# A change to a kernel

A Trainium2 kernel in raw Bass. Each change is traced through the code before it is run; then its result is given, and at the end why.

## The inputs

From the reference program:

~~~python
D_MODEL = 1024
BATCH = 1
SEQ = 1024
DEPTH = 1
DEC_BATCH = 8
DEC_SEQ = 1
PAST_LEN = 8192
PAGE_SIZE = 128
MIX_WIDTH = D_MODEL
HGRN_WIDTH = MIX_WIDTH // 2
HGRN_HEADS = 4
HGRN_DK = HGRN_WIDTH // HGRN_HEADS
HGRN_DV = HGRN_WIDTH // HGRN_HEADS
HGRN_CHUNK = 64
POOL_WIDTH = MIX_WIDTH - HGRN_WIDTH
POOL_WINDOWS = (2, 4, 8, 16)
POOL_GROUPS = len(POOL_WINDOWS)
POOL_GROUP_DIM = POOL_WIDTH // POOL_GROUPS
POOL_STATE = max(POOL_WINDOWS) - 1
IN_PROJ = 4 * HGRN_WIDTH + POOL_WIDTH
MEM_LEN = 256
X_HEADS = 4
X_HEAD_DIM = D_MODEL // X_HEADS
D_FF = -(-8 * D_MODEL // (3 * 256)) * 256
EPS = 1e-6
kernel_name = "hgrn2_pool_hybrid_decode_step"
_drawn_inputs = setup_inputs
def setup_inputs(seed: int = 0) -> dict:
    key = jax.random.key(seed)
    ks = jax.random.split(key, 24)
    f32 = jnp.float32
    nrm = lambda k, s, sc: jax.random.normal(k, s, f32) * sc
    gain = lambda k, s: 1.0 + 0.02 * jax.random.normal(k, s, f32)
    return {
        "x_prompt": nrm(ks[0], (BATCH, SEQ, D_MODEL), 1.0),
        "x_sample": nrm(ks[1], (DEC_BATCH, DEC_SEQ, D_MODEL), 1.0),
        "mem_prompt": nrm(ks[2], (BATCH, MEM_LEN, D_MODEL), 1.0),
        "state_hgrn": nrm(ks[3], (DEPTH, DEC_BATCH, HGRN_HEADS, HGRN_DK, HGRN_DV), 0.3),
        "state_pool": nrm(ks[4], (DEPTH, DEC_BATCH, POOL_STATE, POOL_WIDTH), 1.0),
        "cache_mem_k": nrm(ks[5], (DEPTH, DEC_BATCH, MEM_LEN, X_HEADS, X_HEAD_DIM), 1.0),
        "cache_mem_v": nrm(ks[6], (DEPTH, DEC_BATCH, MEM_LEN, X_HEADS, X_HEAD_DIM), 1.0),
        "g_mix": gain(ks[7], (DEPTH, D_MODEL)),
        "w_in": nrm(ks[8], (DEPTH, D_MODEL, IN_PROJ), D_MODEL ** -0.5),
        "hgrn_lb": nrm(ks[9], (DEPTH + 1, HGRN_WIDTH), 0.1),
        "hgrn_norm": gain(ks[10], (DEPTH, HGRN_WIDTH)),
        "pool_mix": nrm(ks[11], (DEPTH, POOL_GROUPS, POOL_GROUP_DIM, POOL_GROUP_DIM), POOL_GROUP_DIM ** -0.5),
        "pool_scale": gain(ks[12], (DEPTH, POOL_WIDTH)),
        "w_out": nrm(ks[13], (DEPTH, MIX_WIDTH, D_MODEL), MIX_WIDTH ** -0.5),
        "g_mem": gain(ks[14], (DEPTH, D_MODEL)),
        "w_mem_kv": nrm(ks[15], (DEPTH, D_MODEL, 2 * D_MODEL), D_MODEL ** -0.5),
        "g_cross": gain(ks[16], (DEPTH, D_MODEL)),
        "w_cq": nrm(ks[17], (DEPTH, D_MODEL, D_MODEL), D_MODEL ** -0.5),
        "w_co": nrm(ks[18], (DEPTH, D_MODEL, D_MODEL), D_MODEL ** -0.5),
        "g_ffn": gain(ks[19], (DEPTH, D_MODEL)),
        "w_ffn_in": nrm(ks[20], (DEPTH, D_MODEL, 2 * D_FF), D_MODEL ** -0.5),
        "w_ffn_out": nrm(ks[21], (DEPTH, D_FF, D_MODEL), D_FF ** -0.5),
        "g_final": gain(ks[22], (D_MODEL,)),
    }
def setup_inputs(seed=0):
    import zlib
    import numpy as np
    out = dict(_drawn_inputs(seed))
    spreads = {}
    factors = {'hgrn_norm': 8.0,
     'pool_scale': 5.286,
     'g_mem': 2.876,
     'g_cross': 8.0,
     'g_ffn': 4.561,
     'g_final': 2.816}
    for name, (base, spread) in spreads.items():
        noise = np.random.default_rng([zlib.crc32(name.encode()), seed]).standard_normal(out[name].shape)
        drawn = base * np.exp(spread * noise) if base else spread * noise
        out[name] = __import__('jax').numpy.asarray(drawn.astype(out[name].dtype))
    for name, factor in factors.items():
        out[name] = (out[name] * factor).astype(out[name].dtype)
    return out
~~~

## The kernel

This version passes the check below. Parts that the changes do not touch are left out, as marked.

~~~python
from contextlib import ExitStack
import numpy as np
import concourse.bass as bass
from concourse import mybir
from concourse.alu_op_type import AluOpType as ALU
ACT = mybir.ActivationFunctionType
F32 = mybir.dt.float32
F32R = mybir.dt.float32r
I32 = mybir.dt.int32
AX_X = mybir.AxisListType.X
P = 128
D = 1024
KB = D // P
TP = 1024
NS = 8
T = TP + NS
CH = 344
# ... lines 18 to 29 left out
GROUPS = ((0, 4), (4, 4), (8, 8), (16, 6))
# ... lines 31 to 34 left out
KP = KB // 2
# ... lines 36 to 49 left out
    n, done, scaled = 0, 4, 0
    for p in ph:
        p.first, p.done, p.scaled = n, done, scaled
# ... lines 53 to 56 left out
def hybrid_layer(nc, t):
    t = {name: ap[0] if name in PER_LAYER else ap for name, ap in t.items()}
    phases = make_phases()
    ph = {p.name: p for p in phases}
    after = {a.name: b for a, b in zip(phases, phases[1:])}
    after["in0"] = None
    TAIL = ph[f"in{FB - 1}"]
    with ExitStack() as ctx:
        def sem(name):
            return ctx.enter_context(nc.semaphore(name))
        base = 16512
        spot = [base]
        def put(name, shape, dt=F32, at=None):
            free = int(np.prod(shape[1:])) * 4
            off = spot[0] if at is None else at
            if at is None:
                spot[0] += (free + 31) // 32 * 32
            assert off + free <= 229344, (name, off + free)
            return nc.alloc_sbuf_tensor_at(name, list(shape), dt, offset=off)
# ... lines 76 to 83 left out
        ones = put("ones", [P, P])
# ... lines 85 to 96 left out
        eps = put("eps", [P, 1])
# ... lines 98 to 104 left out
        Z = T * 4
# ... lines 106 to 124 left out
        utok = put("utok", [32, W], at=r0 + 13 * Z)
        fs = put("fs", [P, H, NS], at=r1 + 14 * 2048 + 512)
        psums = put("psums", [P, H, NS], at=r1 + 14 * 2048 + 640)
        qz = put("qz", [P, H, NS, 32], at=r0 + 19 * Z)
        otok = put("otok", [P, P], at=r0 + 18 * Z)
        pmix = keep[:, :].rearrange("p (g c) -> p g c", g=H)
        r2 = r0 + 16 * Z
        sqacc = put("sqacc", [P, T], at=r2)
        xnew = put("xnew", [P, 2, CH], at=r2 + Z)
        xsq = put("xsq", [P, 2, CH], at=r2 + Z + 2 * CH * 4)
        qT = put("qT", [P, KB, T], at=r0)
        o_lo = put("o_lo", [P, KB, T], F32R, at=r0)
        o_hi = put("o_hi", [P, KB, T], F32R, at=r0 + 8 * Z)
        g2 = r0 + 8 * Z
        m_hi = put("m_hi", [P, KB, M], F32R, at=g2)
        m_lo = put("m_lo", [P, KB, M], F32R, at=g2 + 8192)
        mtok = put("mtok", [P, 2, D], at=g2 + 16384)
        memc = [put(f"memc{n}", [P, KB, P], at=(g2 + 24576, r2 + 32768)[n]) for n in range(2)]
        mjunk = put("mjunk", [P, D], at=g2 + 28672)
        kvT = put("kvT", [P, 16, M], at=r2)
        vnat = put("vnat", [P, 2, D], at=r2 + 16384)
# ... lines 146 to 153 left out
        kc = [put(f"kc{n}", [P, D], at=g2 + 24576 + n * 4096) for n in range(2)]
        v_at = (r2 + 38400, r2 + 8192)
        vc = [[put(f"vc{g}{s}", [P, D], at=v_at[g] + s * 4096) for s in range(2)] for g in range(2)]
# ... lines 157 to 162 left out
        qn = put("qn", [P, D], F32R, at=r2 + 24576 + 4096)
        sp_ = put("sp_", [NS * H, 2, P], at=r2 + 24576 + 12288)
        so = put("so", [P, D], at=r2)
        smask = keep[:, 0:256].rearrange("p (b c) -> p b c", b=NS)
        spT = keep[:, 256:320].rearrange("p (a c) -> p a c", a=2)
        spz = keep[:, 320:384].rearrange("p (a c) -> p a c", a=2)
        s_lo = put("s_lo", [P, KB, T], F32R, at=r0)
        s_hi = put("s_hi", [P, KB, T], F32R, at=r0 + 8 * Z)
# ... lines 171 to 177 stand in the diff
        xf = put("xf", [P, KB, T], at=r0 + 18 * Z)
        xsq2 = put("xsq2", [P, 2, CH], at=r2 + Z)
        raw7 = [put("raw_c", [P, 2, KB, P], at=g2), raw]
        wh7 = [w_hi[n // 2][:, KP * (n % 2):KP * (n % 2 + 1), :] for n in range(4)]
        wl7 = [w_lo[n // 2][:, KP * (n % 2):KP * (n % 2 + 1), :] for n in range(4)]
        for n in range(3):
            wh7.append(put(f"wh7_{n}", [P, KP, P], F32R, at=g2 + 8192 + n * 4096)[:, :, :])
            wl7.append(put(f"wl7_{n}", [P, KP, P], F32R, at=g2 + 10240 + n * 4096)[:, :, :])
        sum2, sum3 = (put(f"sum{2 + n}", [P, KP, P], at=w_lo_at[1] + 2048 * n)[:, :, :] for n in range(2))
        first2, first3 = (put(f"first{2 + n}", [P, KP, P], at=r2 + Z + 2048 * n)[:, :, :] for n in range(2))
        sum4 = put("sum4", [P, KP, P], at=g2 + 20480)
# ... lines 189 to 191 left out
        part_b = put("part_b", [P, 4, Q], at=r2 + Z)
        part = [part_a[:, n, :] for n in range(2)] + [part_b[:, n, :] for n in range(4)]
        sg = {0: (put("sg0_hi", [P, 4, T], F32R, at=r0 + 4 * Z), put("sg0_lo", [P, 4, T], F32R, at=r0)),
              4: (put("sg4_hi", [P, 4, T], F32R, at=r0 + 12 * Z), put("sg4_lo", [P, 4, T], F32R, at=r0 + 8 * Z)),
              8: (x_hi, x_lo), 16: (s_hi, s_lo)}
# ... lines 197 to 203 stand in the diff
        junk = put("junk", [P, D], at=r0 + 8 * Z + 2 * 4096)
        WARM = 7
        PARTS = ((0, 3), (3, 6), (6, 8))
        FIRST_CHUNKS = ((0, 0), (1, 0), (0, 1), (1, 1), (0, 2), (1, 2))
        pm = ctx.enter_context(nc.psum_tensor("pm", [P, 8, 512], F32))
        bank = [pm[:, b, :] for b in range(8)]
# ... lines 210 to 217 left out
        evac = sem("evac")
# ... lines 219 to 263 left out
        fs_made = sem("fs_made")
        new_made = sem("new_made")
        out_done = [sem(f"out_done{s}") for s in range(4)]
# ... lines 267 to 273 stand in the diff
        u_turned = sem("u_turned")
        utok_made = sem("utok_made")
        pool_step = sem("pool_step")
# ... lines 277 to 353 left out
        sg_in, SG_OLD = load_in[0:8], (48, 96, 96, 96, 96, 96, 96, 80)
        acc_made = sem("acc_made")
        gfin_in = sem("gfin_in")
# ... lines 357 to 362 stand in the diff
        block = ctx.enter_context(nc.Block())
        stores = [0]
        def stripe_src(p, j, s):
# ... lines 366 to 381 left out
            else:
                f0 = int(name[4:])
                fb = dict(GROUPS)[f0]
# ... lines 385 to 390 left out
        def raw_slot(p, i, s):
            if p.name == "kv":
                tile = KV_RAW[i][:, s, :, :]
                if KV_RAW[i] is raw:
                    return tile, raw_in[s], p.first * 8 + 16 * KV_COUNT[i]
                return tile, raw_b_in[s], 16 * KV_COUNT[i]
# ... lines 397 to 403 stand in the diff
            return (n // 3) * CH + (n % 3) * P, (P, P, CH - 2 * P)[n % 3]
        def first(i):
            return isinstance(i, int) and i == 0
# ... lines 407 to 423 left out
        def group_of(f):
            f0, fb = [g for g in GROUPS if g[0] <= f][-1]
            hi, lo = sg[f0]
            return hi[:, f - f0, :], lo[:, f - f0, :], sg_raw[f0][:, f - f0, :]
# ... lines 428 to 431 left out
        def _(sp):
            def load_stripe(p, i, s, wait=True):
# ... lines 434 to 439 left out
                kb = v.shape[1]
                src = v[:, :, bass.ds(i * step + (off + extra), P)]
# ... lines 442 to 444 left out
                else:
                    sp.dma_start(raw[:, s, 0:kb, :], src).then_inc(raw_in[s], 16)
            sp.dma_start(gains[:, 0, :], t["g_mix"].rearrange("(k p) -> p k", p=P),
                         allow_slow_non_contiguous=True).then_inc(gmix_in, 16)
            load_stripe(phases[0], 0, 0, False)
            load_stripe(phases[0], 0, 1, False)
            for n in range(9):
                c, (k0, k1) = n // 3, PARTS[n % 3]
                sp.dma_start(xc[:, c, k0:k1, :], t["x_cols"][c, :, k0:k1, :]).then_inc(x_in[n], 16)
# ... lines 454 to 474 left out
            def load_pair(i, par, s):
                sp.dma_start(raw7[par][:, s, :, :],
                             w_in7[:, :, bass.ds(lin(i, par, P, HEAD * P + s * FF), P)]).then_inc(raw7_in[par][s], 16)
            def store_row(f, par, row):
                sp.dma_start(t["s_rows"][:, bass.ds(f, 1), :].squeeze(1), row[:, :]).then_inc(row_out[par], 16)
# ... lines 480 to 533 left out
            for p in phases:
# ... lines 535 to 623 left out
                if p is phases[-1]:
                    sp.dma_start(gfin[:, :], t["g_final"].rearrange("(k p) -> p k", p=P),
                                 allow_slow_non_contiguous=True).then_inc(gfin_in, 16)
                if p is TAIL:
# ... lines 628 to 639 left out
                if p.name == "kv":
                    sp.wait_ge(evac, p.done + KB)
# ... lines 642 to 644 left out
                    for s in range(2):
                        load_values(0, s)
                    sp.wait_ge(kv_nat, 2)
                    sp.dma_start(t["mem_v"][0].rearrange("(a p) h d -> p a (h d)", p=P), vnat[:, :, :]).then_inc(stored, 16)
# ... lines 649 to 661 stand in the diff
        def nxt(p, i, s, last):
            if s == 0:
                return p, i, 1
            if not last:
# ... lines 666 to 676 left out
        def _(pool):
# ... lines 678 to 681 left out
            pool.memset(ones[:, :], 1.0).then_inc(setup, 1)
# ... lines 683 to 693 left out
            pool.memset(eps[:, :], EPS).then_inc(setup, 1)
            pool.memset(pad[:, :], 0.0).then_inc(sq_made, 2)
            for g, w in enumerate(POOLW):
# ... lines 697 to 705 left out
            def v_copy(i, s):
                p_ = 2 * i + s
                pool.wait_ge(evac, ph["gu"].done)
# ... lines 709 to 716 left out
            def sample_v():
                pool.memset(vdup[:, :, :], 0.0).then_inc(vd_made, 1)
                pool.memset(qz[:, :, :, :], 0.0).then_inc(qz_made, 1)
                pool.wait_ge(evac, ph["qfi"].done + 8 * NC)
# ... lines 721 to 725 left out
            def pooling(g):
# ... lines 727 to 731 left out
                if g == 0:
                    for n in range(4):
                        pool.wait_ge(new_out[n], NEW_STORES)
                    pool.wait_ge(os_done, 1)
                pool.wait_ge(evac, ph["gu"].done + NC * (g + 1))
                cur = u_[:, g, 0:TP]
                for l in range(g + 1):
# ... lines 739 to 741 left out
                    for a, b in ((sh, TP // 2), (TP // 2, TP)):
                        step(pool.tensor_tensor(dst[:, a:b], cur[:, a:b], cur[:, a - sh:b - sh], ALU.add))
# ... lines 744 to 748 left out
            def mixer_end():
                c0, c1 = slice(0, CH), slice(CH, 2 * CH)
# ... lines 751 to 758 left out
                for h in range(H):
                    pool.wait_ge(yhi2_made, h + 1)
                    pool.tensor_tensor(y_lo[:, h, c1], q_[:, h, c1], y_hi[:, h, c1].bitcast(F32),
                                       ALU.subtract).then_inc(ya_made, 1)
# ... lines 763 to 782 stand in the diff
                        n = nxt(p, i, s, last)
                        count = n[0].first + 2 * n[1] + n[2]
                        pool.wait_ge(lo_made, count)
# ... lines 786 to 791 left out
            def sample_values():
                pool.wait_ge(evac, p.done)
# ... lines 794 to 805 left out
            def squares(p, i, s, c):
                e = 6 * i + 3 * s + c
                at = 0 if p.name == "out" else 8 * NC
                slot = (3 * s + c) % 2
                pool.wait_ge(xsum, at + e + 1)
                pool.wait_ge(setup, 10)
                sq = (xsq if p.name == "out" else xsq2)[:, slot, :]
                xn = xnew[:, slot, :] if p.name == "out" else xf[:, bass.ds(2 * i + s, 1), c * CH:(c + 1) * CH].squeeze(1)
                pool.tensor_tensor(sq, xn, xn, ALU.mult).then_inc(sq_made, 1)
                pool.wait_ge(sq_made, at + e + 3)
                cc = sqacc[:, c * CH:(c + 1) * CH]
                pool.tensor_tensor(cc, cc, sq, ALU.add).then_inc(sq_added, 1)
                pool.wait_ge(sq_added, at + e + 1)
            def weight_sums(i, par):
# ... lines 820 to 836 left out
                pool.tensor_tensor(a21, a21, a22, ALU.add).then_inc(sums_made, 1)
# ... lines 838 to 856 left out
            for p in phases:
                if p.name == "out":
                    mixer_end()
                if p.name in ("out", "co"):
                    pool.wait_ge(evac, p.done + 1)
# ... lines 862 to 910 left out
        def _(act):
            def split_hi(p, i, s, free):
# ... lines 913 to 918 left out
                act.activation(w_hi[s][:, :, :], src, ACT.Copy).then_inc(hi_made, 1)
# ... lines 920 to 931 left out
            def x_square(n):
# ... lines 933 to 936 left out
                act.activation(junk[0:rows, :], xt[n][0:rows, :], ACT.Square, accum_out=ss[0:rows, n:n + 1]).then_inc(x_sq, 1)
            def x_round(n):
                c, (k0, k1) = n // 3, PARTS[n % 3]
                act.wait_ge(x_in[n], 16)
                act.activation(x_hi[:, k0:k1, c * CH:(c + 1) * CH], xc[:, c, k0:k1, :], ACT.Copy).then_inc(x_rounded, 1)
            def x_factors(c):
                act.wait_ge(x_sq, 4 * c + 3)
                r_ = rtok[:, 3 * c:3 * c + 3]
                act.activation(r_, ss[:, 3 * c:3 * c + 3], ACT.Ln, scale=1.0 / D, bias=eps[:, 0:1]).then_inc(x_sq, 1)
                act.wait_ge(x_sq, 4 * c + 4)
                act.activation(r_, r_, ACT.Exp, scale=-0.5).then_inc(r_made, 1)
# ... lines 948 to 969 left out
            def silu(h):
                act.wait_ge(evac, p.done + NC * (8 + h + 1))
                act.activation(q_[:, h, :], q_[:, h, :], ACT.Silu).then_inc(q_act, 1)
            for m in range(2, p.stripes):
# ... lines 974 to 977 left out
                if m == 5:
                    act.wait_ge(evac, p.done + 12)
                    act.activation(f_, f_, ACT.Sigmoid, scale=-1.0).then_inc(k_act, 1)
                    act.wait_ge(k_act, 1)
                    act.wait_ge(chain, 6)
                    for h in range(H):
                        act.activation(f_[:, h, :], f_[:, h, :], ACT.Copy, scale=omlb[:, h:h + 1]).then_inc(k_act, 1)
# ... lines 985 to 987 left out
            def gates(i, s):
                n = 2 * i + s
                act.preload_act_table_set(LN_EXP)
                act.activation(hg["lf"][:, :, :], f_[:, :, bass.ds(n * P, P)], ACT.Ln, scale=-1.0,
                               bias=1.0).then_inc(lf_made, 1)
# ... lines 993 to 1003 left out
                act.activation(hg["e2"][:, :, :], hg["d"][:, :, :], ACT.Exp, scale=-1.0).then_inc(exp_d, 1)
            def kv_read(i, s):
# ... lines 1006 to 1009 left out
                act.activation(hg["vt"][:, :, :], bank[4].rearrange("p (h c) -> p h c", h=H),
                               ACT.Copy).then_inc(kv_out, 1)
# ... lines 1012 to 1014 left out
            def cols(c):
                return slice(c * CH, T if c == 2 else (c + 1) * CH)
            def squares(c):
# ... lines 1018 to 1021 left out
                act.activation(i_[:, :, cols(c)], q_[:, :, cols(c)], ACT.Square).then_inc(osq_made, 1)
            def factors(c):
                for h in range(H):
                    act.wait_ge(osum, H * c + h + 1)
                    act.activation(i_[:, h, cols(c)], bank[OSUM_BANKS[c][h]][:, 0:CH], ACT.Ln, scale=1.0 / P,
                                   bias=eps[:, 0:1]).then_inc(rn_made, 1)
                act.wait_ge(rn_made, 5 * c + H)
                act.activation(i_[:, :, cols(c)], i_[:, :, cols(c)], ACT.Exp, scale=-0.5).then_inc(rn_made, 1)
            def u_rows(g):
                if g == 0:
                    for n in range(4):
                        act.wait_ge(new_out[n], NEW_STORES)
                act.wait_ge(u_turned, g + 1)
                act.activation(utok[0:23, g * P:(g + 1) * P], bank[4][0:23, 0:P], ACT.Copy).then_inc(utok_made, 1)
# ... lines 1036 to 1046 left out
            act.wait_ge(evac, p.done + 7 * NC)
            act.activation(g_[:, 0:3, :], g_[:, 0:3, :], ACT.Sigmoid).then_inc(g_act, 1)
            act.wait_ge(evac, p.done + 7 * NC + 2)
            act.activation(g_[:, 3, 0:2 * CH], g_[:, 3, 0:2 * CH], ACT.Sigmoid).then_inc(g_act, 1)
            def mixer_end():
                def round_a(c):
                    for h in range(H):
                        act.wait_ge(*((og_made, h + 1) if c == 0 else (og2_made, H * (c - 1) + h + 1)))
                        act.activation(y_hi[:, h, cols(c)], q_[:, h, cols(c)],
                                       ACT.Copy).then_inc(yhi_made if c == 0 else yhi2_made, 1)
                def round_b(c):
                    for g in range(H):
                        act.wait_ge(mixed, H * c + g + 1)
                        act.wait_ge(*((og_made, g + 1) if c == 0 else (og2_made, H * (c - 1) + g + 1)))
                        act.activation(y_hi[:, 4 + g, cols(c)], bank[MIX_BANKS[g]][:, 0:CH], ACT.Copy,
                                       scale=pscale[:, g:g + 1]).then_inc(yb_hi, 1)
                round_a(0)
                act.wait_ge(evac, ph["gu"].done + 8 * NC)
# ... lines 1065 to 1073 left out
            def norm_factors(n):
# ... lines 1075 to 1077 left out
                act.wait_ge(evac, ph["cq"].done if n == 1 else ph["in0"].done)
                act.activation(r3_, pm[:, 3:6, 0:CH], ACT.Ln, scale=1.0 / D, bias=eps[:, 0:1]).then_inc(rb_made, 1)
                act.wait_ge(rb_made, 2 * n)
                act.activation(r3_, r3_, ACT.Exp, scale=-0.5).then_inc(rb_made, 1)
# ... lines 1082 to 1088 left out
            def memory_in():
# ... lines 1090 to 1096 left out
                act.activation(rtok[:, 9:11], ss[:, 9:11], ACT.Ln, scale=1.0 / D, bias=eps[:, 0:1]).then_inc(mem_sq, 1)
                act.wait_ge(mem_sq, 3)
                act.activation(rtok[:, 9:11], rtok[:, 9:11], ACT.Exp, scale=-0.5).then_inc(mem_sq, 1)
            def q_block(n):
                if not first(n):
                    act.wait_ge(sc_done, n)
                act.wait_ge(evac, ph["kv"].done)
                act.activation(qs[:, :, :], qT[:, :, n * P:(n + 1) * P], ACT.Copy).then_inc(qs_made, 1)
            def exps(n):
# ... lines 1106 to 1108 left out
                for h in range(H):
                    last = act.activation(pr[:, h, :], wide(0)[:, h * XD:(h + 1) * XD], ACT.Exp, scale=SCALE,
                                          bias=nmax[:, h:h + 1], accum_out=den[:, h:h + 1])
                last.then_inc(ex_made, 1)
            def keys_values(p):
                act.wait_ge(qd_zero, 1)
                act.wait_ge(evac, ph["kv"].done)
# ... lines 1116 to 1118 left out
                for i in range(p.stripes // 2):
                    split_next(p, i, 0, False)
                    if i == 0:
                        act.wait_ge(qn_turned, 1)
                        act.activation(qn[:, :], wide(2)[:, :], ACT.Copy).then_inc(qn_hi, 1)
# ... lines 1124 to 1131 left out
            def natural(x):
                act.wait_ge(kv_turned, x + 1)
                act.activation(vnat[:, x, :], wide((2, 4)[x]), ACT.Copy).then_inc(kv_nat, 1)
            def attention():
                natural(0)
                natural(1)
                for n in range(PAIRS):
                    act.wait_ge(pt_done, n + 1)
                    act.wait_ge(pv_done, n + 1)
                    act.activation(prT[:, :, :], wide(2).rearrange("p (k c) -> p k c", k=KB), ACT.Copy).then_inc(pt_out, 1)
# ... lines 1142 to 1148 left out
            def silu_chunk(p, i, c, row):
                act.wait_ge(evac, p.done + 6 * i + c + 1)
                cc = row[:, c * CH:(c + 1) * CH]
                act.activation(cc, cc, ACT.Silu).then_inc(silu_made, 1)
            def token_hi(k):
                act.wait_ge(t_dve, OLD + 4 * (k // 4) + 4)
                act.wait_ge(mm_done, ph["in0"].done)
                act.activation(th[:, k, :], xf[:, k, :], ACT.Copy).then_inc(th_made, 1)
            def weight_hi(i, par, n):
# ... lines 1158 to 1165 left out
                act.activation(wh7[n], weight_part(i, par, n), ACT.Copy).then_inc(wh7_made, 1)
# ... lines 1167 to 1186 left out
            def seven(i, par):
                if late(i, par, 1):
                    weight_hi(i, par, 6)
                for c in range(2):
# ... lines 1191 to 1193 left out
                    act.activation(part[c], bank[c][:, 0:Q], ACT.Copy).then_inc(part_made, 1)
# ... lines 1195 to 1203 left out
            def group_hi(f):
                hi, _, row = group_of(f)
                act.wait_ge(sg_in[f % 8], SG_OLD[f % 8] + 16 * (f // 8 + 1))
                act.activation(hi, row, ACT.Copy).then_inc(sg_hi, 1)
# ... lines 1208 to 1217 left out
            def sample_softmax():
                act.wait_ge(ssm, 2)
                act.activation(sp_[:, :, :], bank[7][0:32, 0:M].rearrange("p (a c) -> p a c", a=2), ACT.Exp, scale=SCALE,
                               bias=sst[:, 1:2], accum_out=sst[:, 2:3]).then_inc(sex, 1)
            for p in phases[2:]:
# ... lines 1223 to 1227 left out
                elif p.name == "kv":
# ... lines 1229 to 1231 left out
                    for d in range(2):
                        rows = slice(64 * d, 64 * d + 64)
                        act.activation(so[rows, d * 512:(d + 1) * 512], bank[6 + d][rows, :], ACT.Copy).then_inc(so_out, 1)
# ... lines 1235 to 1240 left out
                elif p is TAIL:
# ... lines 1242 to 1244 left out
                            split_next(p, 0, 1, True)
                    for f in range(4):
                        group_hi(f)
# ... lines 1248 to 1263 stand in the diff
        def _(dve):
            dve.memset(ss[:, :], 1.0).then_inc(chain, 1)
            dve.memset(fac[:, 1:16], 0.0).then_inc(evac, 4)
# ... lines 1267 to 1269 left out
            for a in (0, 64):
                dve.tensor_tensor(sel[a:a + 64, :], ident[a:a + 64, a:a + NS], ident[a:a + 64, a + 32:a + 32 + NS],
                                  ALU.add).then_inc(sel_made, 1)
# ... lines 1273 to 1277 left out
            def x_rest(n):
                c, (k0, k1) = n // 3, PARTS[n % 3]
                at = slice(c * CH, (c + 1) * CH)
                dve.wait_ge(x_rounded, n + 1)
                dve.tensor_tensor(x_lo[:, k0:k1, at], xc[:, c, k0:k1, :], x_hi[:, k0:k1, at].bitcast(F32),
# ... lines 1283 to 1292 left out
            def first_evac(q):
                s, c = FIRST_CHUNKS[q]
                dve.wait_ge(*((rb_part, c + 1) if c < 2 else (rb_made, 1)))
                dve.wait_ge(mm_done, phases[0].done + q + 1)
                dve.tensor_tensor(proj[:, 4 + s, c * CH:(c + 1) * CH], bank[q][:, 0:CH], rb[:, c * CH:(c + 1) * CH],
                                  ALU.mult).then_inc(evac, 1)
# ... lines 1299 to 1304 left out
            def bounds_made():
                dve.wait_ge(r_made, 4)
                dve.tensor_tensor(lbw[:, 2, :], lbw[:, 0, :], lbw[:, 1, :], ALU.add).then_inc(chain, 1)
# ... lines 1308 to 1327 left out
            def plain_evac(p, i, s, c, dst):
                dve.wait_ge(mm_done, p.done + 6 * i + 3 * s + c + 1)
                dve.tensor_tensor(dst, bank[c][:, 0:CH], rb[:, c * CH:(c + 1) * CH], ALU.mult).then_inc(evac, 1)
# ... lines 1331 to 1351 left out
            for m in range(2, p.stripes):
                for c in range(NC):
# ... lines 1354 to 1360 left out
                    if (m, c) == (6, 2):
                        dve.wait_ge(k_act, 1 + H)
                        dve.tensor_scalar(fs[:, :, :], f_[:, :, TP:T], -1.0, 1.0, ALU.mult, ALU.add).then_inc(fs_made, 1)
# ... lines 1364 to 1373 left out
            def decays(i, s):
                n = 2 * i + s
                dve.wait_ge(lf_made, n + 1)
                dve.tensor_tensor_scan(flat(hg["b"]), keep[:, :], flat(hg["lf"]), 0.0, ALU.mult,
                                       ALU.add).then_inc(b_made, 1)
# ... lines 1379 to 1426 left out
            def cols(c):
# ... lines 1428 to 1433 left out
            def sample_mean(g):
                us = u_[:, g, TP:T]
                dve.wait_ge(spooled, 2 * g + 1)
                dve.tensor_tensor(psums[:, g, :], psums[:, g, :], us, ALU.add).then_inc(spooled, 1)
                dve.wait_ge(spooled, 2 * g + 2)
                dve.scalar_tensor_tensor(us, psums[:, g, :], 1.0 / POOLW[g], us, ALU.mult, ALU.subtract).then_inc(spooled, 1)
            def scale(c):
# ... lines 1441 to 1445 left out
            def gate(c):
                dve.wait_ge(g_act, c + 1)
                for h in range(H):
                    dve.wait_ge(o_scaled, H * c + h + 1)
                    dve.tensor_tensor(q_[:, h, cols(c)], q_[:, h, cols(c)], g_[:, h, cols(c)], ALU.mult).then_inc(og2_made, 1)
            for n in range(PAIRS):
                i, s = n // 2, n % 2
                dst = proj[:, 16 + n if n < H else 8 + n, :]
                if n == H:
                    for x in range(4):
                        dve.wait_ge(new_out[x], NEW_STORES)
# ... lines 1457 to 1513 left out
            def residual(p):
                at = 0 if p.name == "out" else 8 * NC
                def body(i, last):
                    for s in range(2):
                        for c in range(NC):
# ... lines 1519 to 1525 left out
                            dve.tensor_tensor(xn, bank[c][:, 0:CH], xh.bitcast(F32), ALU.add).then_inc(evac, 1)
                            dve.wait_ge(evac, p.done + e + 1)
                            dve.tensor_tensor(xn, xn, xl.bitcast(F32), ALU.add).then_inc(xsum, 1)
# ... lines 1529 to 1570 left out
            def memory_in():
                dve.wait_ge(setup, 10)
                dve.tensor_reduce(comb[:, :], ident[:, :].rearrange("p (j c) -> p c j", j=4), AX_X,
                                  ALU.add).then_inc(comb_made, 1)
# ... lines 1575 to 1599 left out
            def keys_values(p):
                def turned_evac(j):
                    dve.wait_ge(mm_done, p.done + j + 1)
                    dve.tensor_tensor(kvT[:, j, :], bank[4 + j % 2][:, 0:M], rbm[:, :], ALU.mult).then_inc(evac, 1)
# ... lines 1604 to 1668 left out
            def classical(p, row, rows, n0, between):
                for i in range(p.stripes // 2):
# ... lines 1671 to 1675 left out
                    for c in range(NC):
# ... lines 1677 to 1679 left out
                        dve.wait_ge(evac, p.done + 6 * i + 3 + c + 1)
# ... lines 1681 to 1715 left out
            def seven(i, par):
# ... lines 1717 to 1720 left out
                def quad(n, q, out, other, needs):
                    for c in range(2):
# ... lines 1723 to 1727 left out
                        dve.tensor_tensor(out(c), bank[2 * (n % 4) + c][:, 0:Q], part[other + c], ALU.add).then_inc(quad_made, 1)
# ... lines 1729 to 1738 left out
                quad(2, 2, lambda c: part[2 + c], 0, None)
# ... lines 1740 to 1743 left out
                quad(3, 4, lambda c: part[4 + c], 2, 2)
# ... lines 1745 to 1749 left out
                quad(5, 10, lambda c: part[2 + c], 2, 4)
# ... lines 1751 to 1755 left out
            def group_lo(f):
                hi, lo, row = group_of(f)
                dve.wait_ge(sg_hi, OLD + f + 1)
                dve.tensor_tensor(lo, row, hi.bitcast(F32), ALU.subtract).then_inc(sg_lo, 1)
# ... lines 1760 to 1766 left out
                classical(p, fa, [fb_last], HEAD, between)
            def y_part(c, k0, k1):
                if (c, k0) == (0, 0):
# ... lines 1770 to 1795 stand in the diff
                    for n in range(2):
                        dve.wait_ge(row_out[n], ROW_OLD[n] + 16 * 10)
                else:
                    dve.wait_ge(acc_made, 8 * NC)
                    dve.wait_ge(evac, p.done)
                def body(i, last):
                    if last and p is phases[-1]:
                        last_pair()
                        return
                    for s in range(2):
                        for c in range(NC):
                            e = 6 * i + 3 * s + c
                            at_ = (bass.ds(2 * i + s, 1), slice(c * CH, (c + 1) * CH))
                            a = acc[:, at_[0], at_[1]].squeeze(1)
                            dve.wait_ge(mm_done, p.done + e + 1)
                            add = x_hi[:, at_[0], at_[1]].squeeze(1).bitcast(F32) if first else a
                            dve.tensor_tensor(a, bank[c][:, 0:CH], add, ALU.add).then_inc(evac, 1)
                            if first:
                                dve.wait_ge(evac, p.done + e + 1)
                                dve.tensor_tensor(a, a, x_lo[:, at_[0], at_[1]].squeeze(1).bitcast(F32),
                                                  ALU.add).then_inc(acc_made, 1)
# ... lines 1817 to 1825 left out
            for p in phases[2:]:
# ... lines 1827 to 1839 left out
                elif p is TAIL:
                    in_tail(p)
                else:
# ... lines 1843 to 1851 stand in the diff
                    last = pe.matmul(out, w_lo[s][:, k, :], hi[:, k, x0:x0 + cols], start=False, stop=(k == kb - 1))
                last.then_inc(mm_done, 1)
            def chunk(p, i, s, c, hi, lo, kb=KB):
                if c == 0:
                    pe.wait_ge(lo_made, p.first + 2 * i + s + 1)
                pe.wait_ge(evac, p.done + 6 * i + 3 * s - 2 + c)
                stripe_chunk(p, i, s, c, hi, lo, kb)
# ... lines 1859 to 1867 left out
            def first_chunk(q):
                s, c = FIRST_CHUNKS[q]
                pe.wait_ge(lo_made, s + 1)
                out, at = bank[q][:, 0:CH], slice(c * CH, (c + 1) * CH)
                started = ((mm_done, 4), (turned, 1), (ap_done, 1), (o_done, 2), (pv_done, 1), (ssc_made, 1))
                for k in range(KB):
                    for n, (k0, _) in enumerate(PARTS):
                        if s == 0 and k == k0:
# ... lines 1876 to 1884 left out
            for _ in range(WARM):
                pe.matmul(bank[7][:, :], ones[:, :], keep[:, :], start=True, stop=True)
# ... lines 1887 to 1890 left out
            for c in range(NC):
                if c == 0:
                    pe.wait_ge(lo_made, 3)
                pe.wait_ge(evac, ph["qfi"].done + 1 + c)
                stripe_chunk(ph["qfi"], 1, 0, c, x_hi, x_lo)
# ... lines 1896 to 1990 left out
            def turn_u(g):
                pe.wait_ge(evac, ph["gu"].done + NC * (g + 1))
# ... lines 1993 to 2026 left out
            def mixer_end():
# ... lines 2028 to 2031 left out
                pe.wait_ge(evac, ph["gu"].done + 8 * NC)
# ... lines 2033 to 2064 left out
            def seven(i, par):
# ... lines 2066 to 2072 left out
                def prod(n, hi_lo, ready):
                    hi, lo = hi_lo
# ... lines 2075 to 2083 left out
                def taken(q, head_done=None):
                    def ready(c):
                        if late(i, par, 1):
                            pe.wait_ge(quad_made, lin(i, par, 14, q + c + 1 - 14))
                        elif head_done is not None:
                            pe.wait_ge(evac, head.done + 6 * HEAD - head_done + c)
                    return ready
                prod(0, x_part(0, 0), taken(6, 2))
                prod(1, x_part(1, 0), taken(10, 0) if late(i, par, 1) else lambda c: pe.wait_ge(evac, head.done + 6 * HEAD))
# ... lines 2093 to 2118 left out
            def keys_values(p):
# ... lines 2120 to 2127 left out
                for i in range(p.stripes // 2):
                    for s in range(2):
                        pe.wait_ge(lo_made, p.first + 2 * i + s + 1)
                        pe.wait_ge(evac, p.done + 2 * i + s - 1)
# ... lines 2132 to 2144 left out
                    if i == 6:
                        pe.wait_ge(evac, p.done + KB)
# ... lines 2147 to 2149 left out
                pe.wait_ge(evac, ph["co"].done)
# ... lines 2151 to 2208 left out
            def sample_turn():
                pe.wait_ge(so_out, 2)
                for k in range(KB):
                    rows = slice(64 * (k // 4), 64 * (k // 4) + 64)
# ... lines 2213 to 2215 left out
            for p in phases[2:]:
# ... lines 2217 to 2236 left out
                elif p is TAIL:
# ... lines 2238 to 2241 left out
                            chunk(p, 0, s, c, x_hi, x_lo)
                else:
                    f0 = int(p.name[4:])
                    fb = dict(GROUPS)[f0]
# ... lines 2246 to 2264 stand in the diff
                    square_totals(q // 2 - 1)
            square_totals(2)
INS = ["x_prompt", "x_sample", "mem_prompt", "state_hgrn", "state_pool", "cache_mem_k", "cache_mem_v", "g_mix",
       "w_in", "hgrn_lb", "hgrn_norm", "pool_mix", "pool_scale", "w_out", "g_mem", "w_mem_kv", "g_cross", "w_cq",
# ... lines 2269 to 2275 left out
def kernel(**inputs):
# ... lines 2277 to 2280 left out
    for name in INS:
        arrays["in_" + name] = a = np.ascontiguousarray(inputs[name])
        t[name] = nc.dram_tensor("in_" + name, a.shape, mybir.dt.from_np(a.dtype), kind="ExternalInput").ap()
    for name, shape in OUTS:
        t[name] = nc.dram_tensor("out_" + name, shape, F32, kind="ExternalOutput").ap()
    x = np.concatenate([inputs["x_prompt"].reshape(TP, D), inputs["x_sample"].reshape(NS, D)], axis=0)
    arrays["in_x_cols"] = a = np.ascontiguousarray(x.reshape(NC, CH, KB, P).transpose(0, 3, 2, 1))
    t["x_cols"] = nc.dram_tensor("in_x_cols", a.shape, mybir.dt.from_np(a.dtype), kind="ExternalInput").ap()
    m = inputs["mem_prompt"].reshape(2, P, KB, P)
    arrays["in_mem_cols"] = a = np.ascontiguousarray(m.transpose(0, 3, 2, 1))
    t["mem_cols"] = nc.dram_tensor("in_mem_cols", a.shape, mybir.dt.from_np(a.dtype), kind="ExternalInput").ap()
# ... lines 2292 to 2295 left out
    y = np.ascontiguousarray(outs["y_cols"].transpose(2, 1, 0)).reshape(T, D)
    outs["mem_k_cols"] = np.ascontiguousarray(outs["mem_k_cols"].transpose(2, 1, 0)).reshape(1, 1, M, H, XD)
    return (y[:TP].reshape(1, TP, D), y[TP:].reshape(NS, 1, D)) + tuple(outs[name] for name, _ in OUTS[1:])
~~~

## The check

Each version is built for the chip and then run in the instruction-level simulator with its race detector on. The run must end, and the outputs must be finite and agree with the reference within bounds. A version can fail by a data race, a semaphore race, a deadlock, NaN or inf, wrong values, a read of memory that it has not written, or a refusal by the build. The simulator fills memory that was never written with NaN and refuses most reads of bytes that still belong to an earlier tile.

## Change 1, to the kernel above

~~~diff
--- before.py
+++ after.py
@@ -171,7 +171,7 @@
         acc = put("acc", [P, KB, T], at=r2)
         r3 = r0 + 24 * Z
         fa = put("fa", [P, T], at=r3)
-        fp = put("fp", [P, 2, CH], at=r3 + Z)
+        fp = put("fp", [P, 2, 388], at=r3 + Z)
         fb_last = put("fb_last", [P, T], at=r3 + Z)
         th = put("th", [P, KB, T], F32R, at=r0)
         tl = put("tl", [P, KB, T], F32R, at=r0 + 18 * Z)
@@ -197,7 +197,7 @@
         sg_raw = {0: put("sg0_raw", [P, 4, T], at=r0), 4: put("sg4_raw", [P, 4, T], at=r0 + 8 * Z),
                   8: put("sg8_raw", [P, KB, T], at=x_lo_at), 16: put("sg16_raw", [P, KB, T], at=r0)}
         sqfin = put("sqfin", [P, T], at=r3)
-        gfin = put("gfin", [P, KB], at=r3 + Z + 2 * CH * 4)
+        gfin = put("gfin", [P, KB], at=r3 + Z + 3136)
         rbf = put("rbf", [P, T], at=r3 + 2 * Z)
         xc = put("xc", [P, NC, KB, CH], at=r0 + 12 * Z)
         xt = [put(f"xt{n}", [P, D], at=(r1 if n < 7 else r0 + 8 * Z - 7 * 4096) + n * 4096) for n in range(9)]
@@ -267,7 +267,6 @@
         new_out, y_out, NEW_STORES = out_done, out_done[0:3], 32
         osq_made = sem("osq_made")
         osum = sem("osum")
-        orr_made = sem("orr_made")
         og_made = sem("og_made")
         ya_made = sem("ya_made")
         past_turned = sem("past_turned")
@@ -357,6 +356,7 @@
         pool_zero = sem("pool_zero")
         yfac = sem("yfac")
         y_made = sem("y_made")
+        y_pool = sem("y_pool")
         fsq_made = sem("fsq_made")
         fsq_added = sem("fsq_added")
         fsum = sem("fsum")
@@ -397,7 +397,8 @@
             before = p.first * 8 - (64 if p.first > ph["kv"].first else 0)
             return raw[:, s, :, :], raw_in[s], before + 16 * i + 16
         LAST = phases[-1].stripes // 2 - 1
-        Y_SENT = ((0, 3), (0, 7), (1, 3), (1, 7), (2, 3), (2, 5), (2, 7))
+        LAST_COLS = (slice(0, 388), slice(388, 776), slice(776, T))
+        Y_SENT = ((0, 0, 4), (0, 4, 8), (1, 0, 2), (1, 2, 5), (1, 5, 8), (2, 0, 2), (2, 2, 5), (2, 5, 8))
         LAST_PAIR = ((0, 0), (1, 0), (0, 1), (1, 1), (0, 2), (1, 2))
         LAST_DONE = [max(q for q, (s, c) in enumerate(LAST_PAIR) if c == third) for third in range(NC)]
         def y_block(n):
@@ -649,13 +650,18 @@
                     for n in range(1, NS):
                         for s in range(2):
                             load_values(n, s)
-            for n, (c, k1) in enumerate(Y_SENT):
-                k0 = Y_SENT[n - 1][1] + 1 if n and Y_SENT[n - 1][0] == c else 0
-                part_of_y = (slice(None), slice(k0, k1 + 1), slice(c * CH, (c + 1) * CH))
-                sp.wait_ge(y_made, n + 1)
+            by_pool, by_dve = 0, 0
+            for c, k0, k1 in Y_SENT:
+                part_of_y = (slice(None), slice(k0, k1), LAST_COLS[c])
+                if c and k0 == 0:
+                    by_pool += 1
+                    sp.wait_ge(y_pool, by_pool)
+                else:
+                    by_dve += 1
+                    sp.wait_ge(y_made, by_dve)
                 sp.dma_start(t["y_cols"][part_of_y], acc[part_of_y]).then_inc(y_out[c], 16)
             for c in range(NC):
-                sp.wait_ge(y_out[c], NEW_STORES + 16 * (3 if c == 2 else 2))
+                sp.wait_ge(y_out[c], NEW_STORES + 16 * (2 if c == 0 else 3))
             sp.wait_ge(new_out[3], NEW_STORES)
             sp.wait_ge(kn_out, 16)
             sp.wait_ge(stored, 16 * 5)
@@ -763,20 +769,29 @@
             def final_squares():
                 pool.wait_ge(fprod, 3 * NC)
                 pool.memset(sqfin[:, :], 0.0).then_inc(fsq_added, 1)
-                def one(i, s, c, e, slot):
-                    a = acc[:, bass.ds(2 * i + s, 1), c * CH:(c + 1) * CH].squeeze(1)
+                def add(cols, e, slot):
+                    pool.wait_ge(fsq_made, e + 1)
+                    cc = sqfin[:, cols]
+                    pool.tensor_tensor(cc, cc, fp[:, slot, 0:cols.stop - cols.start], ALU.add).then_inc(fsq_added, 1)
+                def one(i, s, cols, e, slot):
+                    a = acc[:, bass.ds(2 * i + s, 1), cols].squeeze(1)
                     pool.wait_ge(evac, p.done + e + 1)
                     pool.wait_ge(fsq_added, e + 1)
-                    pool.tensor_tensor(fp[:, slot, :], a, a, ALU.mult).then_inc(fsq_made, 1)
-                    pool.wait_ge(fsq_made, e + 1)
-                    cc = sqfin[:, c * CH:(c + 1) * CH]
-                    pool.tensor_tensor(cc, cc, fp[:, slot, :], ALU.add).then_inc(fsq_added, 1)
+                    pool.tensor_tensor(fp[:, slot, 0:cols.stop - cols.start], a, a, ALU.mult).then_inc(fsq_made, 1)
+                    add(cols, e, slot)
                 with pool.Fori(0, LAST) as i:
                     for s in range(2):
                         for c in range(NC):
-                            one(i, s, c, 6 * i + 3 * s + c, c % 2)
-                for q, (s, c) in enumerate(LAST_PAIR[:4]):
-                    one(LAST, s, c, 6 * LAST + q, q % 2)
+                            one(i, s, slice(c * CH, (c + 1) * CH), 6 * i + 3 * s + c, c % 2)
+                for q, (s, c) in enumerate(LAST_PAIR[:3]):
+                    one(LAST, s, LAST_COLS[c], 6 * LAST + q, q % 2)
+                add(LAST_COLS[1], 6 * LAST + 3, 1)
+                for c in (1, 2):
+                    pool.wait_ge(yfac, (4, 8)[c - 1])
+                    for k in range(2):
+                        y = acc[:, k, LAST_COLS[c]]
+                        last = pool.tensor_tensor(y, y, rbf[:, LAST_COLS[c]], ALU.mult)
+                    last.then_inc(y_pool, 1)
             def split_kv():
                 def body(i, last):
                     for s in range(2):
@@ -1248,16 +1263,24 @@
                 else:
                     down_weights(p)
             act.preload_act_table_set(LN_EXP)
+            act.wait_ge(gfin_in, 16)
+            act.wait_ge(fsq_made, 6)
+            for k in range(2):
+                act.activation(acc[:, k, 388:T], acc[:, k, 388:T], ACT.Copy, scale=gfin[:, k:k + 1])
+            at = phases[-1].done + 6 * LAST
             for third in range(NC):
+                if third == 1:
+                    act.wait_ge(fsq_added, 6 * LAST + 4)
+                    act.wait_ge(evac, at + 4)
+                    act.activation(fp[:, 1, 0:388], acc[:, KB - 1, LAST_COLS[1]], ACT.Square).then_inc(fsq_made, 1)
                 if third == 2:
-                    at = phases[-1].done + 6 * LAST
                     act.wait_ge(fsq_added, 6 * LAST + 5)
                     for s in range(2):
                         act.wait_ge(evac, at + 5 + s)
-                        act.activation(fp[:, s, :], acc[:, KB - 2 + s, 2 * CH:T], ACT.Square).then_inc(yfac, 1)
+                        act.activation(fp[:, s, 0:256], acc[:, KB - 2 + s, LAST_COLS[2]], ACT.Square).then_inc(yfac, 1)
                 act.wait_ge(fsum, third + 1)
-                r_ = rbf[:, third * CH:(third + 1) * CH]
-                act.activation(r_, bank[3 + third][:, 0:CH], ACT.Ln, scale=1.0 / D, bias=eps[:, 0:1]).then_inc(yfac, 1)
+                r_ = rbf[:, LAST_COLS[third]]
+                act.activation(r_, bank[3 + third][:, 0:r_.shape[1]], ACT.Ln, scale=1.0 / D, bias=eps[:, 0:1]).then_inc(yfac, 1)
                 act.wait_ge(yfac, (1, 3, 7)[third])
                 act.activation(r_, r_, ACT.Exp, scale=-0.5).then_inc(yfac, 1)
         @block.vector
@@ -1770,26 +1793,26 @@
                     dve.wait_ge(gfin_in, 16)
                 dve.wait_ge(yfac, (2, 4, 8)[c])
                 for k in range(k0, k1):
-                    y = acc[:, k, c * CH:(c + 1) * CH]
-                    last = dve.scalar_tensor_tensor(y, y, gfin[:, k:k + 1], rbf[:, c * CH:(c + 1) * CH], ALU.mult, ALU.mult)
-                    if (c, k) in Y_SENT:
+                    y = acc[:, k, LAST_COLS[c]]
+                    last = dve.scalar_tensor_tensor(y, y, gfin[:, k:k + 1], rbf[:, LAST_COLS[c]], ALU.mult, ALU.mult)
+                    if any(part[0] == c and part[2] == k + 1 for part in Y_SENT):
                         last.then_inc(y_made, 1)
             def last_pair():
                 p = phases[-1]
                 split_lo((p, LAST, 1))
                 for q, (s, c) in enumerate(LAST_PAIR):
-                    a = acc[:, 2 * LAST + s, c * CH:(c + 1) * CH]
+                    a = acc[:, 2 * LAST + s, LAST_COLS[c]]
                     dve.wait_ge(mm_done, p.done + 6 * LAST + q + 1)
-                    dve.tensor_tensor(a, bank[q % 3][:, 0:CH], a, ALU.add).then_inc(evac, 1)
+                    dve.tensor_tensor(a, bank[q % 3][:, 0:a.shape[1]], a, ALU.add).then_inc(evac, 1)
                     if q == 2:
                         y_part(0, 0, KP)
                     if q == 3:
                         y_part(0, KP, KB)
-                        y_part(1, 0, 2)
+                        y_part(1, 2, 4)
                     if q == 4:
-                        y_part(1, 2, KP)
-                y_part(1, KP, KB)
-                y_part(2, 0, KB)
+                        y_part(1, 4, 6)
+                y_part(1, 6, KB)
+                y_part(2, 2, KB)
             def ffn_down(p):
                 first = p.name == "down0"
                 if first:
@@ -1843,9 +1866,9 @@
                     ffn_down(p)
         @block.tensor
         def _(pe):
-            def stripe_chunk(p, i, s, c, hi, lo, kb=KB, cols=CH, out=None):
+            def stripe_chunk(p, i, s, c, hi, lo, kb=KB, cols=CH, out=None, x0=None):
                 out = bank[c][:, 0:cols] if out is None else out
-                x0 = c * CH
+                x0 = c * CH if x0 is None else x0
                 for k in range(kb):
                     pe.matmul(out, w_hi[s][:, k, :], hi[:, k, x0:x0 + cols], start=(k == 0), stop=False)
                     pe.matmul(out, w_hi[s][:, k, :], lo[:, k, x0:x0 + cols], start=False, stop=False)
@@ -2246,19 +2269,22 @@
                     product(p, *sg[f0], lambda c: pe.wait_ge(sg_lo, OLD + f0 + fb), fb)
             def square_totals(third):
                 pe.wait_ge(fsq_added, 6 * LAST + min(LAST_DONE[third], 3) + 2)
-                out = bank[3 + third][:, 0:CH]
-                last = pe.matmul(out, ones[:, :], sqfin[:, third * CH:(third + 1) * CH], start=True, stop=third < 2)
+                cols = LAST_COLS[third]
+                out = bank[3 + third][:, 0:cols.stop - cols.start]
+                last = pe.matmul(out, ones[:, :], sqfin[:, cols], start=True, stop=third < 2)
                 if third == 2:
                     for s in range(2):
                         pe.wait_ge(yfac, 5 + s)
-                        last = pe.matmul(out, ones[:, :], fp[:, s, :], start=False, stop=s == 1)
+                        last = pe.matmul(out, ones[:, :], fp[:, s, 0:256], start=False, stop=s == 1)
                 last.then_inc(fsum, 1)
             def last_chunk(q):
                 p = phases[-1]
                 s, c = LAST_PAIR[q]
+                cols = LAST_COLS[c]
                 pe.wait_ge(lo_made, p.first + 2 * LAST + s + 1)
                 pe.wait_ge(evac, p.done + 6 * LAST + q - 2)
-                stripe_chunk(p, LAST, s, c, s_hi, s_lo, dict(GROUPS)[int(p.name[4:])], out=bank[q % 3][:, 0:CH])
+                stripe_chunk(p, LAST, s, c, s_hi, s_lo, dict(GROUPS)[int(p.name[4:])], cols=cols.stop - cols.start,
+                             out=bank[q % 3][:, 0:cols.stop - cols.start], x0=cols.start)
             for q in range(6):
                 last_chunk(q)
                 if q in (2, 4):
~~~

### Trace

1. Inventory in diff order.
 - `fp` grows to `[P, 2, 388]`, and `gfin` moves to `r3 + Z + 3136`.
 - Semaphore `orr_made` goes and `y_pool` comes.
 - `LAST_COLS` is (0:388, 388:776, 776:1032). `Y_SENT` becomes eight (c, k0, k1) parts.
 - SP sends the parts, waiting on `y_pool` or `y_made`; the final `y_out` counts change.
 - Pool: the last stripe pair uses the new widths, one square moves to ACT, and Pool multiplies k = 0, 1 by `rbf` for thirds 1 and 2.
 - ACT: in-place gain on `acc[:, 0:2, 388:T]`, one new square, new widths.
 - DVE: `y_part` and `last_pair` use the new columns and skip k = 0, 1 in thirds 1 and 2.
 - PE: `stripe_chunk` takes `x0`; `square_totals` and `last_chunk` use the new widths.

2. Space. Z = 1032·4 = 4128. `fp` takes 2·388·4 = 3104 bytes from r3+Z. `gfin` takes 3136 to 3168, and `rbf` starts 4128 bytes after `fp`'s start. `fp`, `gfin` and `rbf` do not overlap one another. `fb_last` lies over the same 4128 bytes. The old `gfin` (2752 to 2784) also lay inside it, and the stored row covers all of it, so one drained row frees both places. The SP lines that gate the load are left out.

3. Removed name. Does a use of `orr_made` remain? No printed line names it; the rest is left out.

4. PE chunks. `last_chunk` passes `x0=cols.start`. For third 0 that is 0, and `c * CH if x0 is None else x0` tests None, so 0 survives. Widths 388, 388, 256 fit a 512-column fp32 bank. With LAST = 3, q = 0 waits `evac` at p.done+16, which is bank 0's last reader (e = 15). q = 3 waits +19, so bank 0 has been read by q = 0; q = 5 waits +21, so bank 2 has been read by q = 2. Other callers leave `x0` as None and keep `c*CH`.

5. DVE `last_pair`. `a` is `acc[:, 6+s, LAST_COLS[c]]` and the bank slice is `a.shape[1]` wide, so shapes agree. The three ranges tile 0:1032 exactly, so every element of stripes 6 and 7 gets its sum once.

6. Pool counts. The memset makes `fsq_added` 1. The loop does e = 0..17 at CH widths, giving 19. q = 0, 1, 2 do e = 18, 19, 20 in slots 0, 1, 0, giving 22 with `fsq_made` 21. Then `add(LAST_COLS[1], 21, 1)` waits `fsq_made` 22, where ACT must supply the last. ACT waits `fsq_added` 6·3+4 = 22 and `evac` at+4, which is q = 3 = (1,1), and squares `acc[:, 7, 388:776]` into slot 1. Slot 1's last reader was add e = 19, included in 22. The add gives 23.

7. Could two engines on `fsq_made` make a semaphore race? ACT's increment follows `fsq_added` 22, which follows Pool's wait for 21. The waits for 1 to 21 can be met by Pool alone, and 22 needs both. ACT's early `wait_ge(fsq_made, 6)` comes before its own increment in program order, so Pool alone meets it. Ordered.

8. Third 2 squares. ACT waits `fsq_added` 23, after which both `fp` slots have been read: slot 0 at e = 20, slot 1 at e = 21. It writes `[0:256]` of each from `acc[:, 6]` and `acc[:, 7]`, at `evac` at+5 and at+6 (q = 4, 5). PE reads `fp[:, s, 0:256]` after `yfac` 5 and 6. Every byte read is written.

9. Sums. `LAST_DONE` is [1, 3, 5], so the waits are 21, 23, 23. Third 0 at 21 has e up to 19. Columns 344:388 belong to the loop's c = 1, finished by e = 17, plus q = 0, 1. Pool's e = 20 writes 388:776, disjoint from PE's read of 0:388. Third 1 holds loop stripes 0 to 5, q = 2 and ACT's square: all eight. Third 2 holds stripes 0 to 5 plus the two `fp` matmuls. All match a full sum.

10. The gain on k = 0, 1. Suspicion: is a square of the ungained value still outstanding? Loop trip i = 0 makes e = 0..5, the squares of stripes 0 and 1. Six completions of `fsq_made` mean all six have read. Pool had waited `evac` p.done+6, so DVE's writes are also before ACT. `gfin_in` is waited. No later `last_pair` trip touches columns 388:T of stripes 0 or 1. Scaling columns 388:T leaves third 0 ungained, and DVE gains it there with `gfin`.

11. Pool's finish. It waits `yfac` 4 or 8 and multiplies by `rbf[:, LAST_COLS[c]]`. The `yfac` increments come from ACT's Exp, after the gain on the same engine; the Trainium skill's PSUM page calls ScalarE's queue strict FIFO, so the gain's completion precedes. Both operands are SBUF fp32, legal for GpSimd. DVE starts thirds 1 and 2 at k = 2 (`y_part(1, 2, 4)`, `y_part(2, 2, KB)`), so no byte is done twice. The result is (a·g)·r on both paths.
 Only the k = 1 product increments `y_pool`. The warning on the GPSIMD page concerns a core reading another core's partitions; here each core handles its own partitions in order, and the instruction completes when all eight cores have finished, so k = 1's completion covers k = 0.

12. `yfac` sequence: Ln 1, Exp 2; Ln 3, Exp 4; squares 5, 6; Ln 7, Exp 8. The waits (1, 3, 7) and (2, 4, 8) fit.

13. Deadlock walk. PE after q = 2 waits `fsq_added` 21, which needs `evac` at+2, given. ACT then produces `yfac` 2, DVE's `y_part(0, 0, 4)` goes on, and q = 3 is evacuated, reaching at+4. PE issues q = 3 and q = 4, needing only at+1 and at+2, then waits 23, which needs ACT's square at `evac` at+4. DVE at that time waits `yfac` 4 in `y_part(1, 2, 4)`, having already given at+4. Pool adds, PE totals, ACT gives 4. DVE then does q = 4 and, after `y_part(1, 4, 6)`, q = 5. ACT gets at+6 and PE makes the last total. No cycle. Pool waits for `yfac` only after its last add, so it holds up nothing.

14. Stores. DVE increments at (0,3), (0,7), (1,4), (1,7), (2,4), (2,7): six. SP's `by_dve` runs 1 to 6 in the same order. (1,0,2) and (2,0,2) use `y_pool` 1 and 2. k = 1 in third 0 ends no part, so no stray increment arises. Per `y_out`: 2, 3, 3 stores, matching `2 if c == 0 else 3`, waited only at their full total.

15. Operands. ACT Copy with a `[P, 1]` scale appears elsewhere with `omlb`, and the ScalarE page allows pointer scales. Square from SBUF to SBUF is fine. ACT reads banks 3 to 5, each after its own `fsum`, while PE writes another bank.

16. Weighing. No count, range or order was found broken. The riskiest new access is ACT's in-place gain on `acc[:, 0:2, 388:T]`; `act.wait_ge(fsq_made, 6)` closes it against the squares, and the later `yfac` waits close it against Pool. The remaining risk lies in left-out lines, namely a use of `orr_made` or another owner of the moved bytes. The forecast is that the version passes.

Verdict before the run: it passes the check (chance of passing: 90 in 100).

### Result

The version passed the check. It also gave the right result on a Trainium2 chip.

## Why change 1 passed

A near version failed with a semaphore race:

~~~text
SemaphoreRace: Activation (I-2819) increments semaphore 253:fsq_made from 21 to 22 and is not ordered after Pool (I-1631)'s wait for it >= 21, which can be met by Pool (I-1629) (incremented it to 21) and also by this update: on hardware the wait may pass after either.
~~~

From that version to this one:

~~~diff
--- before.py
+++ after.py
@@ -1271,5 +1271,5 @@
             for third in range(NC):
                 if third == 1:
-                    act.wait_ge(fsq_added, 6 * LAST + 3)
+                    act.wait_ge(fsq_added, 6 * LAST + 4)
                     act.wait_ge(evac, at + 4)
                     act.activation(fp[:, 1, 0:388], acc[:, KB - 1, LAST_COLS[1]], ACT.Square).then_inc(fsq_made, 1)
~~~

The easiest place to break is `fsq_made`, which this change gives a second incrementing engine. Pool raises it for squares e = 0 to 20, reaching 21; ACT's new square of `acc[:, KB - 1, LAST_COLS[1]]` raises it to 22. Pool's `add` for e = 20 waits for 21. If ACT's increment were ordered neither after that wait nor after Pool's increment to 21, either engine's increment could meet it.

`act.wait_ge(fsq_added, 6 * LAST + 4)` asks for 22. With the memset counted as 1, the add of e raises `fsq_added` to e + 2, so 22 means the add of e = 20 has completed, and its wait for 21 has therefore passed. Only the later wait for 22 remains, and it needs both engines.

The near version asked for `6 * LAST + 3`, that is 21: the add of e = 19. That already frees slot 1 of `fp`, so the square's data would have been safe; only the semaphore was not. The message says so: Activation's step "from 21 to 22 and is not ordered after" Pool's wait for 21, which is the wait in the add of e = 20, where `add` waits for e + 1. The message supplies the rule: a wait must not be meetable by different unordered increments. The code supplies the counts. This version also gave the right result on the chip; no chip run of the near version is shown.

The trace in hindsight. Step 7 decided it: it tied ACT's increment to `fsq_added` 22 and that to Pool's wait for 21, the exact order the near version lost. Step 6's counts, 21, 22 and 23, recount correctly. Step 16 ranks the in-place gain riskiest, though the run of the near version points to the one-add margin of step 7. Steps 2 and 3 left the load that gates `gfin` and any further use of `orr_made` to unprinted lines; the build, the simulator pass and the chip result raised no fault in either. Step 11 infers completion from ScalarE's strict FIFO queue; the result shows no fault there, but does not isolate that ordering.

To carry over. When a change moves one increment of a counted semaphore to a second engine, check that this engine first waits for proof that every wait for a lower count has passed, or that the increments which that wait counted have been made, not merely that the buffer it writes is free.
